# A change to a kernel

A Trainium2 kernel in Tile. Each change is traced through the code before it is run; then its result is given, and at the end why.

## The inputs

From the reference program:

~~~python
D_MODEL = 1024
BATCH = 1
SEQ = 2048
DEPTH = 1
CHUNK = 64
POOL_WIDTH = D_MODEL // 2
POOL_WINDOWS = (2, 4, 8, 16)
POOL_GROUPS = len(POOL_WINDOWS)
POOL_GROUP_DIM = POOL_WIDTH // POOL_GROUPS
HGRN_HEAD_DIM = 128
HGRN_HEADS = (D_MODEL // 2) // HGRN_HEAD_DIM
HGRN_WIDTH = HGRN_HEADS * HGRN_HEAD_DIM
N_BRANCHES = 2
IN_COLS = POOL_WIDTH + 4 * HGRN_WIDTH + N_BRANCHES * D_MODEL
D_FF = 128 * ((8 * D_MODEL // 3 + 127) // 128)
CONV_WIDTH = 3
EPS = 1e-6
kernel_name = "hybrid_pool_hgrn2_convglu_trunk"
_drawn_inputs = setup_inputs
def setup_inputs(seed: int = 0) -> dict:
    key = jax.random.key(seed)
    ks = jax.random.split(key, 20)
    f32 = jnp.float32
    nrm = lambda k, shape, scale: (jax.random.normal(k, shape, f32) * scale).astype(f32)
    L = DEPTH
    return {
        "x": nrm(ks[0], (BATCH, SEQ, D_MODEL), 1.0),
        "norm1_g": 1.0 + nrm(ks[1], (L, D_MODEL), 0.02),
        "w_in": nrm(ks[2], (L, D_MODEL, IN_COLS), D_MODEL ** -0.5),
        "b_gate": nrm(ks[3], (L, N_BRANCHES * D_MODEL), 0.01),
        "pool_w": nrm(ks[4], (L, POOL_GROUPS, POOL_GROUP_DIM, POOL_GROUP_DIM), POOL_GROUP_DIM ** -0.5),
        "pool_scale": 1.0 + nrm(ks[5], (L, POOL_WIDTH), 0.02),
        "lb_logits": nrm(ks[6], (L, HGRN_WIDTH), 1.0),
        "hgrn_norm_g": 1.0 + nrm(ks[7], (L, HGRN_HEAD_DIM), 0.02),
        "w_pa": nrm(ks[8], (L, POOL_WIDTH, D_MODEL), POOL_WIDTH ** -0.5),
        "w_pb": nrm(ks[9], (L, HGRN_WIDTH, D_MODEL), HGRN_WIDTH ** -0.5),
        "w_o": nrm(ks[10], (L, D_MODEL, D_MODEL), D_MODEL ** -0.5),
        "norm2_g": 1.0 + nrm(ks[11], (L, D_MODEL), 0.02),
        "w_up": nrm(ks[12], (L, D_MODEL, 2 * D_FF), D_MODEL ** -0.5),
        "conv_w": nrm(ks[13], (L, CONV_WIDTH, 2 * D_FF), CONV_WIDTH ** -0.5),
        "conv_b": nrm(ks[14], (L, 2 * D_FF), 0.01),
        "w_down": nrm(ks[15], (L, D_FF, D_MODEL), D_FF ** -0.5),
        "final_g": 1.0 + nrm(ks[16], (D_MODEL,), 0.02),
    }
def setup_inputs(seed=0):
    import zlib
    import numpy as np
    out = dict(_drawn_inputs(seed))
    spreads = {}
    factors = {'norm1_g': 3.888,
     'b_gate': 25.754,
     'pool_scale': 21.117,
     'hgrn_norm_g': 25.895,
     'norm2_g': 15.143,
     'conv_b': 31.219,
     'final_g': 8.174}
    for name, (base, spread) in spreads.items():
        noise = np.random.default_rng([zlib.crc32(name.encode()), seed]).standard_normal(out[name].shape)
        drawn = base * np.exp(spread * noise) if base else spread * noise
        out[name] = __import__('jax').numpy.asarray(drawn.astype(out[name].dtype))
    for name, factor in factors.items():
        out[name] = (out[name] * factor).astype(out[name].dtype)
    return out
~~~

## The kernel

This version passes the check below. Parts that the changes do not touch are left out, as marked.

~~~python
from contextlib import ExitStack
import numpy as np
import concourse.bacc as bacc
import concourse.bass as bass
import concourse.tile as tile
from concourse import mybir
from concourse._compat import with_exitstack
from concourse.bass_utils import run_bass_kernel_spmd
F32 = mybir.dt.float32
F32R = mybir.dt.float32r
U8 = mybir.dt.uint8
AF = mybir.ActivationFunctionType
ALU = mybir.AluOpType
AX = mybir.AxisListType
P = 128
SEQ = 2048
D = 1024
KD = D // P
HEADS = 4
WIDTH = 512
C_U, C_Q, C_F, C_G = 0, 512, 1024, 1536
WINDOWS = (2, 4, 8, 16)
D_FF = 2816
MF = D_FF // P
EPS = 1e-6
TB = 512
NT = TB // P
SB = 1024
R_FORM = ("P1", "P2", "P4")
R_OUT = ("P1", "P6", "P5", "P7", "P4", "P3", "P2")
R_OUT_BANK = {"P1": "A", "P6": "B", "P5": "A", "P7": "B", "P4": "B", "P3": "A", "P2": "A"}
R_OUT_NEW = ("P1", "P6", "P5", "P3", "P2")
R_OUT_ADD = {"P1": ((1, 0, -1), (1, 1, 1), (0, 0, 1), (0, 1, -1)), "P6": ((1, 1, 1),),
             "P5": ((0, 1, 1), (1, 1, -1)), "P7": ((0, 1, -1),), "P4": ((0, 0, 1),),
             "P3": ((1, 1, -1),), "P2": ((1, 0, -1),)}
R_DN = ("P1", "P6", "P2", "P7", "P5", "P4", "P3")
R_DN_BANK = {"P1": "A", "P6": "B", "P2": "A", "P7": "B", "P5": "A", "P4": "B", "P3": "A"}
R_DN_NEW = ("P1", "P6", "P5")
R_DN_ADD = {"P1": ((1, 1, 1), (0, 0, 1), (0, 1, -1)), "P6": ((1, 1, 1),), "P2": ((1, 0, -1),),
            "P7": ((0, 1, -1),), "P5": ((0, 1, 1),), "P4": ((0, 0, 1),), "P3": ((1, 1, -1),)}
OUT = R_OUT, R_OUT_BANK, R_OUT_NEW, R_OUT_ADD
DOWN = R_DN, R_DN_BANK, R_DN_NEW, R_DN_ADD
ORDER = ("P1", "P6", "P5", "P7", "P2", "P4", "P3")
IO_ORDER = ("P1", "P2", "P6", "P5", "P7", "P4", "P3")
FORM = {"P1": "B11", "P2": "B21", "P3": "B22", "P4": "T4", "P5": "T1", "P6": "T2", "P7": "T3"}
FIRST = ("P1", "P6", "P5")
BANK = {"P1": "X", "P2": "X", "P6": "Z", "P7": "Z", "P4": "Z", "P5": "V", "P3": "V"}
# ... lines 48 to 54 stand in the diff
LEAD = 5
X_AT = 1
WARM = 24, 5
GO_IO = (("P2", 1), ("P2", 0))
G_POOL = 4
CW_AT = 2
O_PLACE = 17
FIN_WAIT = 4
AHEAD = 3
ADD_LAG = 3
N_RAW = 8
GROUP = 4
SUM_LAG = 7
N_OPS = 6
LOOKAHEAD = 4
MM_PER_TICK = 6
@with_exitstack
def tile_trunk(
    ctx: ExitStack,
    tc: tile.TileContext,
    x: bass.AP,
    w_in_t: bass.AP,
    w_io: bass.AP,
    pool_wt: bass.AP,
    w_pa: bass.AP,
    w_pb_t: bass.AP,
    w_o: bass.AP,
    w_up_t: bass.AP,
    w_dn: bass.AP,
    params: bass.AP,
    final_g: bass.AP,
    out: bass.AP,
):
    nc = tc.nc
    pe, act, dve, pool, sp = nc.tensor, nc.scalar, nc.vector, nc.gpsimd, nc.sync
    const = ctx.enter_context(tc.tile_pool(name="const", bufs=1))
    small = ctx.enter_context(tc.tile_pool(name="small", bufs=8))
    rawp = ctx.enter_context(tc.tile_pool(name="rawp", bufs=N_RAW))
    opsp = ctx.enter_context(tc.tile_pool(name="opsp", bufs=N_OPS))
    slots = ctx.enter_context(tc.tile_pool(name="slots", bufs=N_SLOTS))
    dram = ctx.enter_context(tc.tile_pool(name="dram", bufs=1, space=bass.MemoryType.DRAM))
    banks = ctx.enter_context(tc.tile_pool(name="banks", bufs=8, space=bass.MemoryType.PSUM))
    def slot(name, cols=TB, dt=F32):
        return slots.tile([P, cols], dt, tag="s", name=name, padded_shape=[P, 528])
    def bank(name, cols=512):
        return banks.tile([P, cols], F32, tag="b", name=name, padded_shape=[P, 512])
    def f32(ap):
        return ap.bitcast(F32)
    tasks = []
    count = [0, None]
    class Task:
        def __init__(self, gen):
            self.gen = gen
            self.wait = 0
            self.live = True
            tasks.append(self)
        def step(self):
            try:
                self.wait = next(self.gen)
            except StopIteration:
                self.live = False
                tasks.remove(self)
    def tick():
        stream.advance(1)
        for t in list(tasks):
            t.wait -= 1
            if t.wait <= 0 and t.live:
                t.step()
    def join(task):
        while task.live:
            task.step()
    def mm(*args, **kw):
        count[1] = pe.matmul(*args, **kw)
        count[0] += 1
        if count[0] % MM_PER_TICK == 0:
            tick()
    added = []
    class Raw:
        def __init__(self, src, plus=None):
            self.src = src
            self.plus = plus
            self.tile = None
            self.last = 0
        def add(self):
            if self.plus is not None:
                added.append(pool.dma_start(self.tile, self.plus, accum_op=ALU.add))
                self.plus = None
    class Stream:
        def __init__(self):
# ... lines 144 to 152 left out
        def raw(self, src, plus=None):
# ... lines 154 to 162 left out
            r.tile = rawp.tile([P, 512], F32, tag="raw", name=f"raw{self.n_raw}")
# ... lines 164 to 183 left out
        def convert(self):
# ... lines 185 to 194 left out
            if key == "pw":
                t = opsp.tile([P, 2, 512], F32, tag="ops", name=f"ops{j}")
                for g in range(4):
                    c = slice(g * P, (g + 1) * P)
# ... lines 199 to 205 left out
            t = opsp.tile([P, 2, 512], F32R, tag="ops", name=f"ops{j}")
# ... lines 207 to 245 left out
    def in_turn(ins):
        tc.add_manual_dep(ins.ins, count[1].ins.name, mybir.DependencyInfo(
# ... lines 248 to 282 left out
    def grouped(src, mv, mg, names):
# ... lines 284 to 288 left out
        return names, [part(mv, 0), part(mv, 1), part(mg, 0), part(mg, 1)]
    kept, keeping, w_both = {}, [], {}
    def keep(key, t, later=False):
# ... lines 292 to 302 left out
        stream.op(key, lambda nm, r=r: r.tile, [r])
# ... lines 304 to 341 left out
    def plan_unit(key, src, kind, i, order, b0):
        mv, mg = proj_tiles(kind, i)
        if b0:
            unit = sums_of_unit(src, mv, mg, lambda p: lambda: kept["in", (kind, i), SUM_OF[p]])
        else:
            unit = weights_of_unit(quarters(src[mv], src[mg]), (kind, i))
# ... lines 348 to 370 left out
    def proj_tiles(kind, i):
        if kind == "fq":
# ... lines 373 to 378 left out
    def sums_of_unit(src, mv, mg, made):
        q = quarters(src[mv], src[mg])
# ... lines 381 to 491 left out
    at = 0
# ... lines 493 to 500 left out
    for _ in range(N_RAW):
# ... lines 502 to 509 left out
    masks = {}
# ... lines 511 to 518 left out
    def setup_task():
# ... lines 520 to 525 left out
        for key, x, off, w in keys:
            nb = 64 // x
            mf = mask_of()
            behind(pool.memset(mf, 1.0), last_root[0] if len(masks) < 6 else added[3])
# ... lines 530 to 538 left out
            masks[key] = m8.rearrange("p (b h) -> p b h", h=x)
        for t in range(2):
# ... lines 541 to 547 left out
            masks[-1 - t] = m8.unsqueeze(1)
# ... lines 549 to 552 left out
        ins = pool.iota(inv[:, 3], pattern=[[1, 16]], base=1, channel_multiplier=0,
                        allow_small_or_imprecise_dtypes=True)
# ... lines 555 to 571 left out
    def chain_t(ps, w_of, xs, start=True, stop=True):
# ... lines 573 to 579 left out
    def n_step(ps, w, xk, j, first, last, mark=None, **kw):
# ... lines 581 to 583 left out
        if mark is not None:
            behind(count[1], mark)
        mm(ps, a, w[:, 1], start=False, stop=False, **kw)
        mm(ps, b, w[:, 0], start=False, stop=last, **kw)
    def warm(n, other=None):
        ps = bank("warm", P)
        for _ in range(n):
# ... lines 591 to 608 left out
    def norm_rows(src, name, xs, after, lag=1):
# ... lines 610 to 624 left out
    def transposed(xs, k, name, gain, ps=None):
        if ps is None:
            ps = bank(f"{name}t{k}")
# ... lines 628 to 630 left out
        act.activation(t, ps, AF.Copy, scale=col(gain + k))
# ... lines 632 to 640 left out
    def forms_a_task(src, gain, forms, full, after=lambda j: None, early=False):
        name = f"{src[0]}{src[1]}_"
        xs = {}
        pts = [bank(f"{name}t{k}") for k in range(4)] if early else []
# ... lines 645 to 668 left out
        for k in range(len(pts), KD):
            key = "B11" if k < 4 else "B21"
            if early:
                ps = bank(f"{name}t{k}")
# ... lines 673 to 684 left out
    def forms_b_task(src, gain, forms, full, after, go, early):
# ... lines 686 to 693 left out
        def turned(k):
            ps = bank(f"{name}t{k}")
# ... lines 696 to 699 left out
        def minus(key, k, ps, x1, c=None, op=ALU.subtract):
# ... lines 701 to 794 left out
    def forms_of(kind, b, gain, after=lambda b: lambda j: None, early=False, go=lambda: True):
# ... lines 796 to 823 left out
        dve.scalar_tensor_tensor(p, s[:, 16:528], 1.0 / w, u[:, 16:528], ALU.mult, ALU.subtract)
        if b == 0:
            dve.tensor_tensor(p[:, :16], s[:, 16:32], inv[:, g], ALU.mult)
            dve.tensor_tensor(p[:, :16], p[:, :16], u[:, 16:32], ALU.subtract)
        md[b, g] = spill(p, f"md{b}_{g}")
    def both(n, w_mix):
        g, c = divmod(n, 2)
        w = stream.get("cw")
        m = slice(g * P, (g + 1) * P)
        ps = bank(f"cw{n}")
        before = count[1]
        mm(ps, w_mix[:, m], w, start=True, stop=True)
        behind(count[1], before)
        stream.used(1)
        t = slot(f"cw{n}")
        act.copy(t, ps)
        q = 2 * c + g // 2
        for d in range(2):
            if (d, q) not in w_both:
                w_both[d, q] = dram.tile([P, 512], F32, tag=f"wb{d}{q}", name=f"wb{d}{q}")
            to = w_both[d, q].rearrange("p (e j m) -> p e j m", e=2, j=2)[:, :, g % 2]
            sp.dma_start(to, t[:, d * 256 : d * 256 + 256].rearrange("p (e m) -> p e m", e=2))
    def spill(t, name):
        d = dram.tile([P, TB], F32, tag=name, name=name)
        act.dma_start(d, t)
        return d
    def fetch(d, name, eng=sp):
        t = slot(name)
        eng.dma_start(t, d)
        return t
    def hgrn_task(b, h, d, q, vd, zd, od):
        def head_of(src, key):
            t = slot(f"{key}{b}_{h}")
            sp.dma_start(t.rearrange("p (c v) -> p c v", c=NT), src[:, :, h * P : (h + 1) * P])
            return t
        vt = head_of(vd, "v")
        ks = slot(f"k{b}_{h}")
        act.activation(d, d, AF.Identity, bias=lbt[:, 2, h : h + 1], scale=lbt[:, 3, h : h + 1])
        act.activation(ks, d, AF.Identity, bias=1.0, scale=-1.0)
        att = slot(f"at{b}_{h}")
        pool.memset(att, 0.0)
        qe, qo = (q.rearrange("p (c b t) -> p c b t", c=NT, t=2)[:, :, :, t] for t in range(2))
        de, do = (d.rearrange("p (c b t) -> p c b t", c=NT, t=2)[:, :, :, t] for t in range(2))
        ae, ao = (att.rearrange("p (c b t) -> p c b t", c=NT, t=2)[:, :, :, t] for t in range(2))
        q1, q2 = (slot(f"q{i}{b}_{h}").rearrange("p (c s x) -> p c s x", c=NT, s=2)
                  for i in (1, 2))
        act.copy(q1[:, :, 1], qe)
        act.copy(q2[:, :, 1], qo)
        dve.tensor_tensor(q1[:, :, 0], qo, do, ALU.mult)
        dve.tensor_tensor(qe, qe, de, ALU.mult)
        dve.tensor_tensor(qo, q1[:, :, 0], de, ALU.mult)
        yield 3
        def mask(key, n):
            m = masks[key]
            return m.unsqueeze(1).to_broadcast([P, n, m.shape[1], m.shape[2]])
        def two_levels(hh):
            nb = P // (4 * hh)
            d5 = d.rearrange("p (c b t h) -> p c b t h", c=NT, t=4, h=hh)
            q5 = q.rearrange("p (c b t h) -> p c b t h", c=NT, t=4, h=hh)
            qv = q.rearrange("p (c b t h) -> p c b t h", c=NT, t=2, h=hh)
            av = att.rearrange("p (c b t h) -> p c b t h", c=NT, t=2, h=hh)
            av2 = att.rearrange("p (c b t h) -> p c b t h", c=NT, t=2, h=2 * hh)
            q2 = q.rearrange("p (c b t h) -> p c b t h", c=NT, t=2, h=2 * hh)
            mvs = {}
            for i in range(0, NT, 2):
                cc = slice(i, i + 2)
                mv = (slot(f"qm{b}_{h}_{hh}_{i}")[:, :384]
                      .rearrange("p (c s x) -> p c s x", c=2, s=3))
                near = mv[:, :, 0].rearrange("p c (b h) -> p c b h", h=hh)
                half = mv[:, :, 1].rearrange("p c (b t h) -> p c b t h", t=2, h=hh)
                far = [mv[:, :, 1 + t].rearrange("p c (b h) -> p c b h", h=2 * hh)
                       for t in range(2)]
                act.copy(near, qv[:, cc, :, 1, :])
                pool.tensor_copy(half[:, :, :, 0, :], q5[:, cc, :, 2, :])
                dve.tensor_tensor(half[:, :, :, 1, :], q5[:, cc, :, 3, :],
                                  d5[:, cc, :, 2, 0:1].to_broadcast([P, 2, nb, hh]), ALU.mult)
                full = [P, 2, nb, 2 * hh]
                dve.tensor_tensor(far[1], far[0], d5[:, cc, :, 1, 0:1].to_broadcast(full),
                                  ALU.mult)
                dve.tensor_tensor(q2[:, cc, :, 1, :], far[1],
                                  d5[:, cc, :, 0, 0:1].to_broadcast(full), ALU.mult)
                mvs[i] = mv
            yield AHEAD
            for i in range(0, NT, 2):
                cc = slice(i, i + 2)
                mv = mvs[i]
                pa_ = bank(f"pl{b}_{h}_{hh}_{i}", 384)
                for c in range(2):
                    ins = pe.matmul(pa_[:, c * 192 : c * 192 + 192],
                                    ks[:, (i + c) * P : (i + c + 1) * P],
                                    mv[:, c].rearrange("p s x -> p (s x)"),
                                    start=True, stop=True)
                    if not (i or c):
                        in_turn(ins)
                ps = pa_.rearrange("p (c s x) -> p c s x", c=2, s=3)
                yield 1
                dve.copy_predicated(av[:, cc, :, 1, :], mask(hh, 2),
                                    ps[:, :, 0].rearrange("p c (b h) -> p c b h", h=hh))
                for t in range(2):
                    dve.copy_predicated(av2[:, cc, :, 1, :], mask(8 * hh + 1 - t, 2),
                                        ps[:, :, 1 + t].rearrange("p c (b h) -> p c b h", h=2 * hh))
            dd = d.rearrange("p (b t h) -> p b t h", t=4, h=hh)
            qq = q.rearrange("p (b t h) -> p b t h", t=4, h=hh)
            kk = ks.rearrange("p (b t h) -> p b t h", t=4, h=hh)
            nb *= NT
            dve.tensor_tensor(qq[:, :, 1, :], qq[:, :, 1, :],
                              dd[:, :, 0, 0:1].to_broadcast([P, nb, hh]), ALU.mult)
            dve.tensor_tensor(dd[:, :, 2, 0:1], dd[:, :, 2, 0:1], dd[:, :, 3, 0:1], ALU.mult)
            dve.tensor_tensor(dd[:, :, 1, 0:1], dd[:, :, 1, 0:1], dd[:, :, 2, 0:1], ALU.mult)
            dve.tensor_tensor(kk[:, :, 0:3, :], kk[:, :, 0:3, :],
                              dd[:, :, 1:4, 0:1].to_broadcast([P, nb, 3, hh]), ALU.mult)
            dve.tensor_tensor(dd[:, :, 0, 0:1], dd[:, :, 0, 0:1], dd[:, :, 1, 0:1], ALU.mult)
        for lv in (0, 1, 2, 4, 6):
            hh = 1 << lv
            if lv in (2, 4):
                yield from two_levels(hh)
                continue
            nb = P // (2 * hh)
            qv = q.rearrange("p (c b t h) -> p c b t h", c=NT, t=2, h=hh)
            av = att.rearrange("p (c b t h) -> p c b t h", c=NT, t=2, h=hh)
            if lv < 2:
                qd, ad = ((q1, ae), (q2, ao))[lv]
                if lv == 1:
                    act.copy(q2[:, :, 0].rearrange("p c (b h) -> p c b h", h=2), qv[:, :, :, 1, :])
                    yield AHEAD
                pa_ = bank(f"pl{b}_{h}_{hh}")
                for c in range(NT):
                    ins = pe.matmul(pa_[:, c * P : (c + 1) * P], ks[:, c * P : (c + 1) * P],
                                    qd[:, c].rearrange("p s x -> p (s x)"),
                                    start=True, stop=True)
                    if not c:
                        in_turn(ins)
                yield 2
                pv4 = pa_.rearrange("p (c s x) -> p c s x", c=NT, s=2)
                dve.copy_predicated(ad, masks[-1 - lv].to_broadcast([P, NT, 64]), pv4[:, :, 1])
                pv4 = pv4[:, :, 0].rearrange("p c (b h) -> p c b h", h=hh)
            else:
                yield AHEAD
                pa_ = bank(f"pl{b}_{h}_{hh}", 256)
                for c in range(NT):
                    ins = pe.matmul(pa_[:hh, c * hh : (c + 1) * hh], ks[:, c * P : c * P + hh],
                                    qv[:, c, 0, 1, :], start=True, stop=True)
                    if not c:
                        in_turn(ins)
                yield 2
                act.copy(av[:hh, :, 0, 1, :], pa_[:hh].rearrange("p (c h) -> p c h", c=NT))
            if lv < 2:
                dve.copy_predicated(av[:, :, :, 1, :], mask(hh, NT), pv4)
            q3 = q.rearrange("p (b t h) -> p b t h", t=2, h=hh)
            k3 = ks.rearrange("p (b t h) -> p b t h", t=2, h=hh)
            d3 = d.rearrange("p (b t h) -> p b t h", t=2, h=hh)
            full = [P, NT * nb, hh]
            if lv:
                dve.tensor_tensor(q3[:, :, 1, :], q3[:, :, 1, :],
                                  d3[:, :, 0, 0:1].to_broadcast(full), ALU.mult)
            dve.tensor_tensor(k3[:, :, 0, :], k3[:, :, 0, :],
                              d3[:, :, 1, 0:1].to_broadcast(full), ALU.mult)
            dve.tensor_tensor(d3[:, :, 0, 0:1], d3[:, :, 0, 0:1], d3[:, :, 1, 0:1], ALU.mult)
        yield 4
        pk = bank(f"pk{b}_{h}")
        for c in range(NT):
            pe.transpose(pk[:, c * P : (c + 1) * P], ks[:, c * P : (c + 1) * P], ident)
        kt = slot(f"kt{b}_{h}")
        act.copy(kt, pk)
        yield 4
        while (b, h) not in state_at:
            yield 1
        zt = head_of(zd, "z")
        pv = bank(f"pv{b}_{h}")
        for c in range(NT):
            pe.matmul(pv[:, c * P : (c + 1) * P], kt[:, c * P : (c + 1) * P],
                      vt[:, c * P : (c + 1) * P], start=True, stop=True)
        ss = slot(f"ss{b}_{h}")
        par = b % 2
        prev = state[h, par]
        sts = [prev]
        for c in range(NT):
            nxt = state[h, 1 - par] if c == NT - 1 else ss[:, c * P : (c + 1) * P]
            dve.scalar_tensor_tensor(nxt, prev, d[:, c * P : c * P + 1],
                                     pv[:, c * P : (c + 1) * P], ALU.mult, ALU.add)
            prev = nxt
            sts.append(nxt)
        yield 4
        po = bank(f"po{b}_{h}")
# ... lines 1008 to 1026 left out
        pt = bank(f"pt{b}_{h}")
# ... lines 1028 to 1041 left out
    class Unit:
        def __init__(self, name, key, emit):
            self.name, self.key, self.emit = name, key, emit
            self.bank = {}
# ... lines 1046 to 1054 left out
        def products(self, p, forms, xs, w):
# ... lines 1056 to 1058 left out
            if kb not in self.bank:
                self.bank[kb] = bank(f"{self.name}_{kb}")
            ps = self.bank[kb]
            before = count[1]
            for k in range(n):
# ... lines 1064 to 1066 left out
                if k == 0:
                    behind(count[1], before)
                mm(ps, wh, xl, start=False, stop=False, skip_group_check=True)
                mm(ps, wl, xh, start=False, stop=k == n - 1, skip_group_check=True)
        def after(self, p):
            bk, t = self.bank, self.t
# ... lines 1073 to 1087 left out
    class Rows:
        def __init__(self, name, key, how, nk, form, acc, ahead=0):
# ... lines 1090 to 1106 left out
        def run(self, p, hold=0, each=lambda k: None, done=lambda j: None, apart=False):
            i, nk, b = self.order.index(p), self.nk, self.bank_of[p]
            new = p in self.new
            if new:
                self.ps[b] = [bank(f"{self.name}_{p}_{j}") for j in range(NT)]
# ... lines 1112 to 1127 left out
            if hold:
                self.make((i + 1) * nk + LEAD - 1)
                ws = [stream.get(self.key) for k in range(nk - hold, nk)]
                for j in range(NT):
                    for n, k in enumerate(range(nk - hold, nk)):
                        step(j, k, ws[n], count[1] if apart and j and not n else None)
# ... lines 1134 to 1143 left out
        for p, at in (("P1", (1, 0)), ("P2", (1, 1)), ("P4", (0, 1))):
# ... lines 1145 to 1153 left out
    def proj_io(b0, forms, late, vd, zd):
# ... lines 1155 to 1159 left out
        def out_v(hf, j, a):
            t = slot(f"v{b0}_{hf}_{j}")
            ins = value(t, a, bk["Y" if hf == 0 else "V"][j])
            if not (b0 or hf):
                behind(ins, stream.low)
            sp.dma_start(vd[hf][:, j, :], t)
        def out_z(hf, j, a):
            t = slot(f"z{b0}_{hf}_{j}")
            ins = value(t, a, bk["Z" if hf == 0 else "V"][j])
            act.activation(t, t, AF.Silu)
            sp.dma_start(zd[hf][:, j, :], t)
            return ins
        def after(p, j):
            if p == "P1":
                act.copy(temp(e1, "e1", j), bk["X"][j])
            elif p == "P2":
                out_v(0, j, (e1[j], "add"))
            elif p == "P6":
                dve.tensor_tensor(temp(u2, "u2", j), e1[j], bk["Z"][j], ALU.subtract)
            elif p == "P7":
                ins = dve.tensor_tensor(temp(u3, "u3", j), bk["Z"][j], e1[j], ALU.subtract)
                forms.setdefault("u3", []).append(ins)
                if b0:
                    out_z(1, j, (u3[j], "add"))
            elif p == "P4":
                ins = out_z(0, j, (e1[j], "from"))
                if not b0:
                    behind(ins, stream.low)
            elif p == "P3":
                out_v(1, j, (u2[j], "sub"))
        for p in IO_ORDER:
            if p == "P7" and not b0:
                setup.append(Task(setup_task()))
            xs = need(forms, FORM[p], late)
            kb = "Y" if p == "P2" else BANK[p]
            if kb not in bk:
                bk[kb] = [bank(f"io{b0}_{kb}_{j}") for j in range(NT)]
            for k in range(4):
                if (p, k) == GO_IO[b0 > 0]:
                    go_io[0] = True
                mark = None
                if p == "P2" and not b0:
                    if k:
                        while len(forms["T2"]) < min(k + 1, 4):
                            late.step()
                        mark = forms["turned"][k + (k > 1)]
                    while len(stream.tiles) < min(10 + k, 12):
                        stream.convert()
                if (p, k, b0) == ("P6", 3, 0):
                    stream.stop = 17
                if (p, k, b0) == ("P7", 0, 0):
                    stream.stop = 21
                if (p, k, b0) == ("P4", 1, 0):
                    forms["gate"] = [out_z(1, j, (u3[j], "add")) for j in range(NT)]
                    behind(forms["gate"][0], forms["low"])
                w = stream.get("io")
                if (p, k, b0) == ("P1", 0, 0):
                    xh, xl = xs[0]
                    for n in range(3):
                        for j in range(NT):
                            mm(bk[kb][j], (xl if n == 2 else xh)[:, j * P : (j + 1) * P],
                               w[:, n % 2], start=n == 0, stop=False, skip_group_check=True)
                    stream.used(1)
                    continue
                for j in range(NT):
                    n_step(bk[kb][j], w, xs[k], j, p in FIRST + ("P2",) and k == 0, k == 3,
                           mark if k > 1 or j > 1 else None, skip_group_check=True)
                    if k == 3:
                        after(p, j)
                stream.used(1)
    def mixer(b0, forms, late):
        vd = [dram.tile([P, NT, 512], F32, tag=f"vd{b0}_{hf}", name=f"vd{b0}_{hf}")
              for hf in range(2)]
        zd = [dram.tile([P, NT, 512], F32, tag=f"zd{b0}_{hf}", name=f"zd{b0}_{hf}")
              for hf in range(2)]
        md, od, gd = {}, {}, {}
        proj_io(b0, forms, late, vd, zd)
        if b0 == 0:
            join(setup[0])
            flat_inv = inv.rearrange("p a b -> p (a b)")
            behind(dve.reciprocal(flat_inv, flat_inv), stream.low)
            prep.append(Task(prepare()))
        queue = []
        taken = [0]
        def runner():
            while taken[0] < 2 * HEADS:
                if queue:
                    taken[0] += 1
                    yield from hgrn_task(*queue.pop(0))
                else:
                    yield 1
        runners = [Task(runner()) for _ in range(N_RUN)]
        fq = {}
        def emit_fq(h):
            def emit(s, hf, a, ps):
                t = slot(f"{'fq'[s]}{b0 + hf}_{h}")
                fq[h, s, hf] = t
                if s == 0:
                    if a is None:
                        act.activation(t, ps, AF.Sigmoid)
                    else:
                        value(t, a, ps)
                        act.activation(t, t, AF.Sigmoid)
                else:
                    g = slot(f"qs{b0 + hf}_{h}")
                    value(t, a, ps)
                    act.activation(g, t, AF.Sigmoid)
                    pool.tensor_tensor(t, t, g, ALU.mult)
                if (s, hf) == (0, 1):
                    for i in range(2):
                        queue.append((b0 + i, h, fq[h, 0, i], fq[h, 1, i], vd[i], zd[i], od))
            return emit
        held = {}
        def pool_run(hf, g, u):
            def gen():
                yield from pool_task(b0 + hf, g, u, md)
            Task(gen())
        def emit_u(i):
            def emit(s, hf, a, ps):
                g = 2 * i + s
                u = slot(f"u{b0 + hf}_{g}", 528)
                value(u[:, 16:528], a, ps)
                if (s, hf) == (1, 1):
                    held["u"] = u
                    return
                pool_run(hf, g, u)
                if (s, hf) == (0, 1):
                    pool_run(1, g + 1, held["u"])
            return emit
        def emit_g(m):
            def emit(s, hf, a, ps):
                t = slot(f"gt{b0 + hf}_{s}_{m}")
                bias = col(o_bg + KD * s + m)
                if a is not None:
                    value(t, a, ps)
                    ps = t
                act.activation(t, ps, AF.Sigmoid, bias=bias)
                gd[s, m, hf] = spill(t, f"gd{b0 + hf}_{s}_{m}")
            return emit
        gates = {}
        def gate(s, m, hf):
            if (s, m, hf) not in gates:
                gates[s, m, hf] = fetch(gd[s, m, hf], f"gl{b0 + hf}_{s}_{m}")
            return gates[s, m, hf]
        pf = {k: [] for k in ("B11", "B21", "B22", "T1", "T2", "T3", "T4")}
        place = [0]
        def pa_task():
            t = {}
            for hf, g in ((0, 0), (0, 1), (1, 0), (1, 2), (1, 1), (1, 3), (0, 2), (0, 3)):
                while (b0 + hf, g) not in md:
                    yield 1
                t[hf, g] = fetch(md[b0 + hf, g], f"mx{b0 + hf}_{g}")
            def form(key, j, x):
                pf[key].append(split(x, f"mf{b0}{key}{j}"))
                in_turn(last_split[0][0])
            def minus(key, j, x0, x1, eng=dve):
                x = slot(f"mf{b0}_{key}{j}")
                ins = in_turn(eng.tensor_tensor(x, x0, x1, ALU.subtract))
                if j and key in ("t1", "t4"):
                    second(ins)
                return x
            def reach(n):
                while place[0] < n:
                    yield 1
            yield from reach(2)
            for j in range(2):
                form("B11", j, t[0, j])
                yield 1
            t1, t2 = [], []
            for j in range(2):
                yield from reach(3 + j)
# ... lines 1331 to 1358 left out
        emits = {"fq": emit_fq, "u": emit_u, "g": emit_g}
# ... lines 1360 to 1376 left out
        def branch(key, s, xs, evac, each):
            ws = {}
            def chain(n, hf):
# ... lines 1380 to 1387 left out
                ps = bank(f"{key}{b0 + hf}_{m}")
# ... lines 1389 to 1461 left out
        while any(t.live for t in runners):
# ... lines 1463 to 1693 left out
    for _ in range(5):
# ... lines 1695 to 1755 left out
~~~

## The check

Each version is built for the chip and then run in the instruction-level simulator with its race detector on. The run must end, and the outputs must be finite and agree with the reference within bounds. A version can fail by a data race, a semaphore race, a deadlock, NaN or inf, wrong values, a read of memory that it has not written, or a refusal by the build. The simulator fills memory that was never written with NaN and refuses most reads of bytes that still belong to an earlier tile. Tile gives a tile its slot at its first write; tiles of one tag take their slots in the order in which the code first writes them, while other ready work may be reordered; a deadlock over slots is found when the kernel is built. The race detector takes semaphore waits and drains, with what follows from them, as order. Queue order serves between TensorE's matmuls and transposes, except in the row-tile case below; on another engine it does not order a compute instruction's write after an earlier compute instruction's read, whatever the distance. It also counts as data races, when nothing orders them, two engines on one PSUM bank and 32-partition quadrant, reads included; two matmuls from different row tiles of one tiling mode into one bank and quadrant; and two Pool instructions in which different Q7 cores both read or both write the same 16 partitions, the cores being counted from each operand's start partition. A wait on an engine's compute instruction covers its earlier compute instructions. Most reads of SBUF or PSUM bytes last written under another tensor's name are refused, padding included.

## Change 1, to the kernel above

~~~diff
--- before.py
+++ after.py
@@ -48,7 +48,7 @@
 PROJ = (("fq", 0), ("g", 0), ("u", 0), ("fq", 1), ("g", 1), ("g", 2), ("fq", 2), ("g", 3),
         ("u", 1), ("g", 4), ("fq", 3), ("g", 5), ("g", 6), ("g", 7))
 M_ORDER = (0, 4, 1, 5, 2, 6, 3, 7)
-N_SLOTS = 77
+N_SLOTS = 67
 N_RUN = 3
 N_HEADS = 2
 GO_AT = 3
~~~

### Trace

1. The diff has one hunk. `N_SLOTS` goes from 77 to 67. Its only printed use is `slots = ctx.enter_context(tc.tile_pool(name="slots", bufs=N_SLOTS))`, tag "s" through `slot()`. No bank, semaphore, shape or index is altered directly.

2. Space. Each slot is padded to `[P, 528]` F32, 2112 bytes per partition. 77 slots take 162,624 bytes and 67 take 141,504. `rawp` takes 8 x 2048 = 16,384 and `opsp` 6 x 4096 = 24,576. The three pools fall from 203,584 to 182,464 bytes, against about 212,992 usable on the Trainium skill's SBUF page. The pool shrinks by 21,120 bytes, so no refusal for space arises from the hunk.

3. Can fewer slots give a stale read or a race? Slots are recycled on tracked releases, and a new first write waits for every accessor of the old tile. A smaller ring adds waits and changes no address expression inside a tile. Closed. What remains is whether the waits can be met: tiles of the tag are first written in code order, so if more than 67 are live at one point of the code, the next first write waits for a reader emitted after it.

4. Long-lived tiles: the activation forms. `FORM` names seven: B11, B21, B22, T4, T1, T2, T3. `proj_io` walks `for k in range(4)` with `xs[k]`, so a form has four parts. Each part is a pair: `xh, xl = xs[0]`, and both are indexed `[:, j * P : (j + 1) * P]` for j up to 3, hence 512 columns each. The weight operands come from F32R tiles. At four bytes an element, one half takes 2048 of a slot's 2112 bytes, so a pair needs two slots. That gives 7 x 4 x 2 = 56. The `split` body is left out; of the printed pools, `slots` is the one with enough room for 56 such halves.

5. Do all 56 stay live through the projections? `ORDER` has all seven products, and `Unit.products` reads `xh` and `xl` in each. `PROJ` has 14 units, ending with g 7. The loop driving them is left out, but a form used by every unit has its last reader in the late units. After the first fq unit, 13 more follow, so none of the 56 can be released before them.

6. Which other tiles are live then? After fq 0, at `(s, hf) == (0, 1)`, `for i in range(2)` appends two tasks, each with a d and a q: 4 slots. `runners = [Task(runner()) for _ in range(N_RUN)]` gives three runners, two of which find an entry. `mm` calls `tick()` every 6 matmuls, and one tick steps every task whose wait has elapsed, so both tasks start in the next unit's matmul stream.

7. First segment of `hgrn_task` up to `yield 3`: first writes of `vt`, `ks`, `att`, and slots for `q1` and `q2`. With d and q each task holds 7. All are used later: `vt` by the pv matmuls, `ks` by every level, `att` by the copies, `q1` by level 0, `q2` by level 1. Two tasks hold 14.

8. Total: 56 + 14 = 70. At 77 that leaves 7. At 67 it is 3 over, before any `qm` tile, `g` or `t` temporary, `gt` spill tile or the 528-column `u` tiles. For the second task, at most 67 - 56 - 7 = 4 slots remain for its d, q, vt, ks, att, q1 and q2.

9. Could reordering free a slot? The first task reads `q1` at level 0, after `yield 3`, and both first segments are emitted in the same tick. A first write in the second task comes earlier in code order than those reads. Other ready work may move ahead, so q1 of task one could perhaps be read first: its level 0 matmul is tied by `in_turn(ins)` to the matmul stream, which may advance. That frees `q1` and then `q2`, a few slots at best. Level 2 then takes two `qm` tiles per task. A third runner can add 7 more when fq 1 arrives, giving 77 with forms.

10. Correction to step 9: relief from later reads is limited, since first writes of the tag stay in code order. `att`, `ks`, `vt`, d and q of each task live to its late stages, 5 each. Two tasks floor at 56 + 10 = 66, plus two `qm` tiles each in `two_levels`, which makes 70 again, with unit temporaries on top. The later point exceeds 67 too.

11. Ranking: slot exhaustion, with the waiting first write ahead of the readers that would free a slot, is the one fault found. It is met when the kernel is built. The residual doubt is the unprinted `split` and the lifetime of the forms. The forecast is a deadlock over slots of tag "s".

Verdict before the run: it deadlocks (chance of passing: 9 in 100).

### Result

The version deadlocked.

~~~text
DeadlockException: Deadlock detected!
Tile q11_0_1459 (needed by I-1461, InstTensorCopy from kernel.py::870) is waiting for a slot of tag 's' of pool 'slots' (bufs=67); all of that tag's slots are held by at0_0_1443, at1_0_1457, f0_0_1378, f1_0_1423, k0_0_1440, k1_0_1454, q0_0_1397, q1_0_1353, q20_0_1446, v0_0_1438, v1_0_1452, x0_f0h_255, x0_f0l_256, x0_f1h_259, x0_f1l_260, x0_f2h_265, x0_f2l_266, x0_f3h_271, x0_f3l_272, x0_f4h_325, x0_f4l_326, x0_f5h_355, x0_f5l_356, x0_f6h_387, x0_f6l_388, x0_f7h_419, x0_f7l_420, x1_B220h_1057, x1_B220l_1058, x1_B221h_1079, x1_B221l_1080, x1_B222h_1096, x1_B222l_1097, x1_B223h_1118, x1_B223l_111 [cut]
Tile ops43_1568 (needed by I-1569, InstTensorCopy from kernel.py::212) is waiting for a slot of tag 'ops' of pool 'opsp' (bufs=6); all of that tag's slots are held by ops37_1388, ops38_1410, ops39_1434, ops40_1481, ops41_1513, ops42_1540.
Tile raw53_1690 (needed by I-1691, InstDMACopy from kernel.py::168) is waiting for a slot of tag 'raw' of pool 'rawp' (bufs=8); all of that tag's slots are held by raw45_1248, raw46_1300, raw47_1322, raw48_1413, raw49_1415, raw50_1484, raw51_1516, raw52_1545.
If the tiles on a line above must be live at the same time, raise bufs= for their tag or give some of them another tag.
  line 1752, in kernel: with tile.TileContext(nc, schedule_with_timeline_sim=True) as tc:
~~~

## Why change 1 failed

Another version passed the same check. Against the failing version (the hunks that bear on the fault; 3 others are left out):

~~~diff
--- before.py
+++ after.py
@@ -46,9 +46,9 @@
 FIRST = ("P1", "P6", "P5")
 BANK = {"P1": "X", "P2": "X", "P6": "Z", "P7": "Z", "P4": "Z", "P5": "V", "P3": "V"}
 PROJ = (("fq", 0), ("g", 0), ("u", 0), ("fq", 1), ("g", 1), ("g", 2), ("fq", 2), ("g", 3),
-        ("u", 1), ("g", 4), ("fq", 3), ("g", 5), ("g", 6), ("g", 7))
+        ("u", 1), ("fq", 3), ("g", 4), ("g", 5), ("g", 6), ("g", 7))
 M_ORDER = (0, 4, 1, 5, 2, 6, 3, 7)
-N_SLOTS = 67
+N_SLOTS = 77
 N_RUN = 3
 N_HEADS = 2
 GO_AT = 3
~~~

Tag `s` is short of slots. `N_SLOTS = 67` sets `bufs=67`, and the first message line has `q11_0_1459` waiting for one.

The activation forms are seven with four parts, each an `h`/`l` pair: 56 slots. `x0_f0h` to `x0_f7l` are 16 of them. Eight more, `x1_B220h` to `x1_B223l`, are the four pairs of form B22. The other 11 printed holders belong to the two head tasks: `f`, `q`, `v`, `k` and `at` for both, plus `q20_0`. 56 + 11 = 67. The list is cut after those 35 names, so the 32 unprinted holders being the other four forms is likely, and it fits exactly.

The first segment of `hgrn_task` holds seven tiles, so two tasks ask for 56 + 14 = 70. The first task's `q1` is absent from the holders, so it had been released. `q11_0` then makes a 68th, for `act.copy(q1[:, :, 1], qe)`. The holders' remaining readers depend on this write or on work behind it, later matmuls included, so nothing frees a slot. The waits of `ops43` and `raw53` are likely the same stall, backed up through the weight stream.

The deciding rule is the message's: all slots of the tag are held by live tiles. In the repair `N_SLOTS = 77` returns the ten slots, a real cure. The original kernel passed on that value, with 7 spare over 70.

On a chip. The build stops while the instructions are being ordered, so no program exists and nothing reaches a chip.

The trace in hindsight. Steps 4, 7 and 8 decided it: 56 + 14 = 70 against 67, in the second task's first segment, which is where the message stops. Step 9 is false in "That frees `q1` and then `q2`": only the first task's `q1` was gone, and `q20_0` still holds its slot. One freed slot leaves 67 held and `q11_0` asking for a 68th. The other counts hold on recount. The later shortage of step 10, 66 + 4 = 70, was never reached and is not run. Steps 4 and 5 rested on the left-out `split` body and projection loop; the `h`/`l` names settle the pairs, and the eight printed `x0_f` pairs fit two forms of four parts.

To carry over. When a shared tag's `bufs` is cut, count the tiles that stay live through the long phase, add the full first segment of every task that can start together, and allow early release only for tiles whose last reader can run before the waiting write.
